# A change to a kernel

A Trainium2 kernel in raw Bass. Each change is traced through the code before it is run; then its result is given, and at the end why.

## The inputs

From the reference program:

~~~python
D_MODEL = 1024
BATCH = 1
SEQ = 1024
DEPTH = 2
DEC_BATCH = 8
DEC_SEQ = 4
PAST_LEN = 2048
PAGE_SIZE = 128
N_MIXERS = 4
GROUP_W = D_MODEL // N_MIXERS
HEAD_DIM = 64
N_HEADS = GROUP_W // HEAD_DIM
CONV_W = 3
DIL_PAIRS = ((128, 1), (512, 4), (2048, 16))
DIL_BLOCK = 128
MAX_WINDOW = 2048
DSA_TOPK = 256
DSA_QBLOCK = 128
IDX_HEADS = 4
IDX_DIM = 32
CHUNK = 128
GMLP_GROUPS = 4
ROPE_THETA = 500000.0
ROPE_FRAC = 4
D_FF = -(-8 * D_MODEL // (3 * 256)) * 256
EPS = 1e-6
SPLIT_SIZES = (GROUP_W,) * 9 + (IDX_HEADS * IDX_DIM, IDX_DIM, IDX_HEADS) + (GROUP_W,) * 2
PROJ_COLS = sum(SPLIT_SIZES)
ATTN_SCALE = HEAD_DIM ** -0.5
kernel_name = "hymba_conv_dilated_dsa_gmlp_step"
_drawn_inputs = setup_inputs
def setup_inputs(seed: int = 0) -> dict:
    key = jax.random.key(seed)
    ks = jax.random.split(key, 24)
    n_pages = PAST_LEN // PAGE_SIZE
    n_pool = (5 * DEC_BATCH * n_pages) // 4
    wb = min(MAX_WINDOW, PAST_LEN)
    def nrm(k, shape, s=1.0):
        return s * jax.random.normal(k, shape, jnp.float32)
    perm = jax.random.permutation(ks[8], n_pool)
    page_table = perm[:DEC_BATCH * n_pages].reshape(DEC_BATCH, n_pages).astype(jnp.int32)
    return {
        "x_prompt": nrm(ks[0], (BATCH, SEQ, D_MODEL)),
        "x_sample": nrm(ks[1], (DEC_BATCH, DEC_SEQ, D_MODEL)),
        "cache_conv_a": nrm(ks[2], (DEPTH, DEC_BATCH, CONV_W - 1, GROUP_W)),
        "cache_k_b": nrm(ks[3], (DEPTH, DEC_BATCH, wb, N_HEADS, HEAD_DIM)),
        "cache_v_b": nrm(ks[4], (DEPTH, DEC_BATCH, wb, N_HEADS, HEAD_DIM)),
        "cache_k_c": nrm(ks[5], (DEPTH, n_pool, PAGE_SIZE, N_HEADS, HEAD_DIM)),
        "cache_v_c": nrm(ks[6], (DEPTH, n_pool, PAGE_SIZE, N_HEADS, HEAD_DIM)),
        "cache_kidx_c": nrm(ks[7], (DEPTH, n_pool, PAGE_SIZE, IDX_DIM)),
        "page_table": page_table,
        "w_in": nrm(ks[9], (DEPTH, D_MODEL, PROJ_COLS), D_MODEL ** -0.5),
        "conv_w_a": nrm(ks[10], (DEPTH, CONV_W, GROUP_W), 0.5),
        "ln_g_d": 1.0 + nrm(ks[11], (DEPTH, GROUP_W), 0.05),
        "ln_b_d": nrm(ks[12], (DEPTH, GROUP_W), 0.02),
        "w_s_d": nrm(ks[13], (DEPTH, GMLP_GROUPS, CHUNK, CHUNK), CHUNK ** -0.5),
        "b_s_d": 1.0 + nrm(ks[14], (DEPTH, GMLP_GROUPS, CHUNK), 0.1),
        "w_o": nrm(ks[15], (DEPTH, D_MODEL, D_MODEL), D_MODEL ** -0.5),
        "w_gate": nrm(ks[16], (DEPTH, D_MODEL, D_FF), D_MODEL ** -0.5),
        "w_up": nrm(ks[17], (DEPTH, D_MODEL, D_FF), D_MODEL ** -0.5),
        "w_down": nrm(ks[18], (DEPTH, D_FF, D_MODEL), D_FF ** -0.5),
        "g_pre_mix": 1.0 + nrm(ks[19], (DEPTH, D_MODEL), 0.05),
        "g_post_mix": 1.0 + nrm(ks[20], (DEPTH, D_MODEL), 0.05),
        "g_pre_ffn": 1.0 + nrm(ks[21], (DEPTH, D_MODEL), 0.05),
        "g_post_ffn": 1.0 + nrm(ks[22], (DEPTH, D_MODEL), 0.05),
    }
def setup_inputs(seed=0):
    import zlib
    import numpy as np
    out = dict(_drawn_inputs(seed))
    spreads = {}
    factors = {'ln_b_d': 2.872}
    for name, (base, spread) in spreads.items():
        noise = np.random.default_rng([zlib.crc32(name.encode()), seed]).standard_normal(out[name].shape)
        drawn = base * np.exp(spread * noise) if base else spread * noise
        out[name] = __import__('jax').numpy.asarray(drawn.astype(out[name].dtype))
    for name, factor in factors.items():
        out[name] = (out[name] * factor).astype(out[name].dtype)
    return out
~~~

## The kernel

This version passes the check below. Parts that the changes do not touch are left out, as marked.

~~~python
from contextlib import ExitStack, contextmanager
import numpy as np
import concourse.bass as bass
from concourse import mybir
ALU = mybir.AluOpType
ACT = mybir.ActivationFunctionType
AX = mybir.AxisListType
F32 = mybir.dt.float32
BF16 = mybir.dt.bfloat16
I32 = mybir.dt.int32
F32R = mybir.dt.float32r
P = 128
D = 1024
DEPTH = 2
SEQ = 1024
DB, DT = 8, 4
# ... lines 17 to 24 left out
FF = 2816
# ... lines 26 to 29 left out
SLOTS = [7, 6, 3, 2, "s", 5, 4]
N_COUNTED = 4
MASKED = ["s", 7, 6, 5, 4, 3, 2]
KC = D // P
FC = FF // P
NS = DB * DT
TILES = SEQ // P + 1
PT = SEQ // P
T = SEQ + NS
TH = T // 3
# ... lines 40 to 61 left out
def tok(n):
    return P if n < PT else NS
def cols(n):
    return slice(n * P, n * P + tok(n))
# ... lines 66 to 127 left out
        c.nc, c.io, c.tag = nc, io, ""
# ... lines 129 to 162 left out
        c.ps = es.enter_context(nc.psum_tensor("ps", [P, NBANK, 512], F32))
        c.xpark = nc.dram_tensor("xpark", (P, KC * T), F32, kind="Internal").ap()
        c.apark = nc.dram_tensor("apark", (P, FC * T), F32, kind="Internal").ap()
        c.ident = sb("ident", [P, P])
        c.ones = sb("ones", [P, P])
        c.eps = sb("eps", [P, 1])
# ... lines 169 to 172 left out
        c.xT = sb("xT", [P, KC, T])
        c.act_at = nc.sbuf_base
        c.act_hi = sb("act_hi", [P, KC, T], F32R)
        c.hT = nc.alloc_sbuf_tensor_at("hT", [P, KC, T], F32, offset=c.act_at)
        c.m_at = nc.sbuf_base
# ... lines 178 to 193 left out
def load_x(c, st):
    nc, io, ps, xT, hT = c.nc, c.io, c.ps, c.xT, c.hT
# ... lines 196 to 211 left out
    with nc.Block() as block:
# ... lines 213 to 303 left out
        def _(dve):
# ... lines 305 to 320 left out
            for q in range(4):
                rows = slice(32 * q, 32 * q + 32)
# ... lines 323 to 347 left out
def early_buffers(c, sem):
    at = [PAGES_AT]
    def place(name, shape):
        t = c.nc.alloc_sbuf_tensor_at(name, shape, F32, offset=at[0])
        at[0] += 4 * int(np.prod(shape[1:]))
        return t
# ... lines 354 to 364 left out
    c.gains = c.nc.alloc_sbuf_tensor_at("gains", [P, 4, KC], F32, offset=GAINS_AT)
# ... lines 366 to 378 left out
    for dst, name in ((c.causal[:, :], "causal"), (c.rep_heads[:, :], "rep_heads"), (c.sum_heads[:, :], "sum_heads"), (c.new_ok[:, :], "new_ok"),
                      (c.bounds[:, :, :].rearrange("p q r -> p (q r)"), "count_bounds")):
# ... lines 381 to 401 left out
def mix_in(c, st):
    nc, io, ps, hT, l = c.nc, c.io, c.ps, c.hT, c.l
# ... lines 404 to 407 left out
    NSTAGE = 4
# ... lines 409 to 447 left out
    rows = {x: NS if x == "s" else P for x in SLOTS}
# ... lines 449 to 478 left out
    NU = len(units)
# ... lines 480 to 487 left out
    NCONST, NLATE = 16 * 6, 16 * 12
    CHUNK_AT = T0 + T1
    SAMPLE_AT = CHUNK_AT + len(chunks)
    SPREAD_AT = SAMPLE_AT + HC + 3
# ... lines 492 to 511 left out
    bank = [i % 2 if i < SPREAD_AT else (0, 1, 5, 6, 7)[(i - SPREAD_AT) % 5] for i in range(NU)]
    turn_bank = [2 if i + TURN_LAG < SPREAD_AT or r % 2 else 4 for r, i in enumerate(roping)]
    turned_before = [max((x for x in range(r) if turn_bank[x] == turn_bank[r]), default=None) for r in range(NTP)]
    before = [max((j for j in range(i) if bank[j] == bank[i]), default=None) for i in range(NU)]
# ... lines 516 to 521 left out
        return sum(units[roping[x]][0] in (IX, CK, BK) for x in range(r) if x % NSTAGE == e)
# ... lines 523 to 528 left out
    with nc.Block() as block:
# ... lines 530 to 580 left out
        def _(pe):
# ... lines 582 to 682 left out
            def gate(x):
# ... lines 684 to 689 left out
                for k in range(2):
                    if tiles[0] < PT:
                        out, bias = ps[:, 3, k * 2 * P:(k + 1) * 2 * P], b_pair[:, k, :, :].rearrange("p n t -> p (n t)")
                    else:
                        out = ps[:, 3, k * 2 * P:k * 2 * P + NS].rearrange("p (b t) -> p b t", b=DB)
                        bias = b_pair[:, k, 0, 0:DT].unsqueeze(1).to_broadcast([2, DB, DT])
# ... lines 696 to 745 left out
        def _(act):
            def unload(i):
                g, n, th = units[i]
                act.wait_ge(proj_done, i + 1)
                if g in ROWS:
# ... lines 751 to 755 left out
                    if i in rope_at:
# ... lines 757 to 762 left out
                        dst = stage[:m, r % NSTAGE, 0:w]
                    else:
                        w = GW
                        dst = c.vn[:m, n, :] if g == DV else c.v["c" if g == CV else "b"][:m, n, :]
# ... lines 767 to 802 left out
            def unturn(r):
# ... lines 804 to 806 left out
                dst = c.mT[:, c.chunk[x]:c.chunk[x] + 2, cols(n)] if g in (CQ, BQ) else c.kT[x][:, :, cols(n)]
# ... lines 808 to 1197 left out
def attend(c, st):
    nc, io, ps, l = c.nc, c.io, c.ps, c.l
# ... lines 1200 to 1214 left out
    S = sb("scores", [P, 2, 2, SEQ])
# ... lines 1216 to 1228 left out
    O_BANK, K_BANK, S_BANK = 4, 5, 7
# ... lines 1230 to 1234 left out
    QB = 4
# ... lines 1236 to 1243 left out
    NSLOT = len(slots)
# ... lines 1245 to 1247 left out
    items = [("k", *it) for it in kitems] + [("v", *it) for it in kitems]
    NQ = NK // QB
# ... lines 1250 to 1258 left out
    def loads_of(i):
        _, x, ci, a, nt, b = items[i]
        dst = slots[i % NSLOT].rearrange("p (t n) -> p t n", t=4)
        src = win[items[i][0]][b]
# ... lines 1263 to 1267 left out
        before = [j for j in range(i % NSLOT, i + 1, NSLOT)]
# ... lines 1269 to 1294 left out
    halves = [(Q, hf, j) for Q in range(NQ) for hf in range(2) for j in range(0, QB, 2)]
# ... lines 1296 to 1315 left out
    for _, todo in waiting:
# ... lines 1317 to 1357 left out
    with nc.Block() as block:
# ... lines 1359 to 1384 left out
        def _(pe):
# ... lines 1386 to 1429 left out
            def quad(Q, hf):
# ... lines 1431 to 1443 left out
                if u and hf and x == "c":
                    pe.wait_ge(q["rep_16"], 1)
                    pe.matmul(ps[:, S_BANK, 0:nt * P], rep_rows_16[:, :], c.mask_s[:, a * P:(a + nt) * P], start=False, stop=True,
                              skip_group_check=True).then_inc(q["qk"], 1)
# ... lines 1448 to 1456 left out
            def turn_probs(g):
# ... lines 1458 to 1465 left out
                bank = K_BANK + g % 2
# ... lines 1467 to 1534 left out
        def _(act):
# ... lines 1536 to 1549 left out
            def copy_keys(i, hf):
                Q, idx, dst, src = keys_of(i, hf)
# ... lines 1552 to 1563 left out
            def copy_probs(g):
                if g % 2:
                    return
                dst, src = probs_of(g)
# ... lines 1568 to 1593 left out
        def _(dve):
            spills = [0]
            def bias_scores(i):
                j, a, w = pieces[i]
                x, n, p = jobs[j]
                N = (n + 1) * P
# ... lines 1600 to 1604 left out
                bias = bias_b[:, SEQ - N + a:SEQ - N + a + w] if x == "b" else c.mask_c[:, mask_at(n)][:, a:a + w]
# ... lines 1606 to 1625 left out
            def copy_keys(i, hf):
                Q, idx, dst, src = keys_of(i + 1, hf)
# ... lines 1628 to 1651 left out
            def copy_probs(g):
                if g % 2 == 0:
                    return
                dst, src = probs_of(g)
# ... lines 1656 to 1675 left out
            def place_queries(x):
# ... lines 1677 to 1680 left out
                for hp in range(2):
                    for hl in range(2):
                        h = 2 * hp + hl
                        rows = slice(64 * hl, 64 * hl + 64)
# ... lines 1685 to 1729 left out
def channel(c, st):
    nc, io, ps, l, xT, mT, hT = c.nc, c.io, c.ps, c.l, c.xT, c.mT, c.hT
    xpark = c.xpark.rearrange("p (k t) -> p k t", k=KC)
    apark = c.apark.rearrange("p (f t) -> p f t", f=FC)
    of = lambda th: slice(th * TH, (th + 1) * TH)
    final = l == DEPTH - 1
    third = lambda a, th: a[:, :, of(th)]
    bank = lambda b: ps[:, b, 0:TH]
    def place(name, at, shape, dt=F32):
        assert at + 4 * int(np.prod(shape[1:])) <= SBUF_END
        return nc.alloc_sbuf_tensor_at(name + c.tag, shape, dt, offset=at)
# ... lines 1741 to 1748 left out
    gains = c.gains
    assert at_scr + 24 * TH <= GAINS_AT
    def y(th, k):
        return y_odd[:, k, :] if th == 1 else y_even[:, k, :] if k < 6 else y_even2[:, k - 6, :]
# ... lines 1753 to 1793 left out
    NQ = 2 * PAIRS
# ... lines 1795 to 1800 left out
    S, R, PB, V = half(0), half(2), half(4), half(6)
# ... lines 1802 to 1812 left out
    far_at = [S5_AT + 4 * FC * TH + 7168, S5_AT + 4 * FC * TH + 7168 + 4 * TH, c.m_at + 30720 + 4 * TH, c.m_at + 8 * TH,
              rest + 4 * FC * TH, rest + 4 * FC * TH + 4 * TH]
    d_hi = [place(f"a_hi{i}", S5_AT + 4 * TH * (6 + i) if i < NEAR else far_at[i - NEAR], [P, TH], F32R) for i in range(FC)]
    far_free = {18: 7 * NQ - 2, 19: 7 * NQ}
    d_lo = place("a_lo", rest, [P, FC, TH], F32R)
    GROUPS = ((0, 8), (8, 14), (14, 22))
    wd_lo_at = [over, S2_AT]
    HI0B_AT = S5_AT + 4 * FC * TH
    wd_hi_at = [(J3_LO_AT, HI0B_AT, HI0B_AT + 3072), tuple(S2_AT + 11264 + 512 * a for a, _ in GROUPS)]
    wd_raw = [place(f"wd_raw{s_}", a, [P, FC, P]) for s_, a in enumerate(wd_lo_at)]
    wd_lo = [place(f"wd_lo{s_}", a, [P, FC, P], F32R) for s_, a in enumerate(wd_lo_at)]
    wd_hi = [[place(f"wd_hi{s_}{g}", at[g], [P, b - a, P], F32R) for g, (a, b) in enumerate(GROUPS)] for s_, at in enumerate(wd_hi_at)]
    sq2, acc2 = place("down_sq", c.m_at + 4224, [P, 2, TH]), place("down_acc", c.m_at + 30720, [P, TH])
    rstd1, rstd2 = c.rstd_y, c.rstd_x
# ... lines 1827 to 1842 stand in the diff
    unit_bank = lambda n: n if n < 7 else (0, 1, 7, 2, 3)[n - 7]
    bank_user = lambda n: max((x for x in range(n) if unit_bank(x) == unit_bank(n)), default=None)
    n_of = {x: n for n, x in enumerate(seq)}
    up = lambda n: seq[n][0] % 2
    nth = [sum(up(x) == up(n) for x in range(n + 1)) for n in range(len(seq))]
    UPS = [n for n in range(len(seq)) if up(n)]
    s = lambda n: c.layer_sem(f"ch_{n}")
    x_in, x1_in, parked, w_in = ([s(f"{n}{i}") for i in range(m)] for n, m in (("x_in", 3), ("x1_in", 3), ("parked", 3), ("w_in", NPRE)))
# ... lines 1851 to 1857 stand in the diff
    w_hi_done, w_lo_done, mm, sg_done, mul = (s(n) for n in ("w_hi", "w_lo", "mm", "silu", "mul"))
    first_out = [s(f"first_out{i}") for i in range(3)]
# ... lines 1860 to 1865 left out
    d_hi_done, d_lo_done, f_used, w_used = (s(n) for n in ("a_hi", "a_lo", "f_used", "wd_used"))
    wd_in = [[s(f"wd_in{s_}{g}") for g in range(3)] for s_ in range(2)]
    wd_hi_done, wd_lo_pool, wd_lo_dve = (s(n) for n in ("wd_hi", "wd_lo_pool", "wd_lo_dve"))
# ... lines 1869 to 1876 stand in the diff
    wd_by_pool = [x for x in wd_his if x[1] < 2]
    wd_pool_nth = {x: i + 1 for i, x in enumerate(wd_by_pool)}
    def wait_f_used(eng, th, i):
        u = KC * th + KC - 1
        if i + 1 in (b for _, b in GROUPS):
            eng.wait_ge(w_used, 3 * u + group_of[i] + 1)
        else:
            eng.wait_ge(f_used, th * (FC - 3) + i + 1 - group_of[i])
    with nc.Block() as block:
        @block.sync
        def _(sp):
# ... lines 1888 to 1895 left out
            def first_park(u):
                j, th = seq[UPS[u]]
                sp.wait_ge(mul, u + 1)
                sp.dma_start(apark[:, j // 2, of(th)], a_raw[:, u % 3, :]).then_inc(first_out[u % 3], 16)
# ... lines 1900 to 1913 left out
            def load_down(u, g):
# ... lines 1915 to 1917 left out
                dst, src, done = wd_raw[u % 2], wd[:, :, (u % KC) * P:(u % KC + 1) * P], wd_in[u % 2][g]
# ... lines 1919 to 1946 left out
            sp.wait_ge(m_root, 6)
# ... lines 1948 to 1968 left out
            for x in range(NX + 4, FC - 2):
# ... lines 1970 to 1974 left out
            load_a(FC - 2)
            load_a(FC - 1)
            load_down(1, 1)
            load_down(1, 2)
# ... lines 1979 to 1990 stand in the diff
                if d == KC - 1:
                    for x in ahead[NX:NX + 4]:
                        load_a(x)
                if u + 2 < NU:
# ... lines 1995 to 1998 left out
                if u + 2 < NU:
# ... lines 2000 to 2004 left out
                if u == x1_at[0]:
# ... lines 2006 to 2008 left out
                for n in range(3):
                    if x1_at[n] <= u < x1_at[n] + 4:
# ... lines 2011 to 2018 stand in the diff
                    n = u // KC - 1
                    sp.wait_ge(x2_done, KC * (n + 1))
                    sp.dma_start(third(xpark, n), third(xT, n)).then_inc(c.x_parked, 16)
            if final:
# ... lines 2023 to 2029 stand in the diff
            load_index_constants(c, sp)
            sp.wait_ge(x1_in[2], 64)
        @block.tensor
        def _(pe):
            def terms(b, hi, lo, x_hi, x_lo, first, end):
                for i, (w, x) in enumerate(((hi, x_lo), (hi, x_hi), (lo, x_hi))):
                    ins = pe.matmul(bank(b), w, x, start=first and i == 0, stop=end and i == 2)
                return ins
            def add_up(rows, b, sem):
                pe.matmul(bank(b), c.ones[:, :], rows, start=True, stop=True).then_inc(sem, 1)
            def mix(d, k, th):
# ... lines 2041 to 2047 stand in the diff
                pe.wait_ge(m_root, 2 * th + 1)
                add_up(y(th, 0), 7, m_sum)
            for d in range(KC):
                pe.matmul(bank(d), wo_hi[:, 0, d * P:(d + 1) * P], act_hi[:, 0, of(0)], start=True, stop=False)
            pe.wait_ge(m_lo, 1)
            for d in range(KC):
                pe.matmul(bank(d), wo_hi[:, 0, d * P:(d + 1) * P], act_lo[:, 0, of(0)], start=False, stop=False)
            pe.wait_ge(wo_lo_done, 1)
            for d in range(KC):
                pe.matmul(bank(d), wo_lo[:, 0, d * P:(d + 1) * P], act_hi[:, 0, of(0)], start=False, stop=False)
            for k in range(1, KC):
                pe.wait_ge(wo_lo_done, k + 1)
                pe.wait_ge(m_lo, k + 1)
                for d in range(KC):
                    ins = mix(d, k, 0)
                    if k == KC - 1:
                        ins.then_inc(m_mm, 1)
# ... lines 2065 to 2071 stand in the diff
                        if d == 0:
                            pe.wait_ge(m_lo, KC * th + k + 1)
# ... lines 2074 to 2076 left out
                    ins.then_inc(m_mm, 1)
# ... lines 2078 to 2081 left out
            for n, (j, th) in enumerate(seq):
                user = bank_user(n)
# ... lines 2084 to 2090 stand in the diff
                    pe.wait_ge(mul if up(user) else sg_done, nth[user])
                if th == 0:
                    pe.wait_ge(w_lo_done, j + 1)
                for k in range(KC):
                    if j == 0:
                        pe.wait_ge(h_lo, KC * th + k + 1)
                    ins = terms(unit_bank(n), w_hi[j][:, k, :], w_lo[j][:, k, :], act_hi[:, k, of(th)], act_lo[:, k, of(th)], k == 0, k == KC - 1)
# ... lines 2098 to 2132 left out
            def sum_y(th):
                pe.wait_ge(d_add, (KC - 1) * (th + 1))
                pe.wait_ge(post, 4 * NQ)
                pe.wait_ge(d_root, th)
                add_up(acc2[:, :], 6, d_sum)
            def take_y(d):
                if d == 0:
                    pe.wait_ge(d_root, 2)
                pe.wait_ge(d_sq, 2 * KC + d + 1)
                pe.matmul(bank(6), c.ones[:, :], sq2[:, d % 2, :] if d else acc2[:, :], start=d == 0, stop=d == KC - 1).then_inc(d_taken, 1)
            def take_x(th, *ks):
                for k in ks:
                    if k == 0:
                        pe.wait_ge(post, 4 * NQ)
                        pe.wait_ge(x2_root, th)
                    pe.wait_ge(x2_sq, KC * th + k + 1)
# ... lines 2149 to 2172 stand in the diff
                if u < 6:
                    pe.wait_ge(a_mul if b < 4 else post, 4 * PAIRS - 3 + b // 2 if b < 4 else 4 * NQ - 1)
                else:
                    pe.wait_ge(y_done, u - 5)
                for i in range(FC):
# ... lines 2178 to 2184 left out
                    if d == 0:
                        pe.wait_ge(d_lo_done, FC * th + i + 1)
                    ins = terms(b, wd_hi[u % 2][g][:, i - a, :], wd_lo[u % 2][:, i, :], d_hi[i][:, :], d_lo[:, i, :], i == 0, i == FC - 1)
                    if i + 1 == end:
# ... lines 2189 to 2213 stand in the diff
                act.activation(act_hi[:, k, of(th)], mT[:, k, of(th)], ACT.Copy).then_inc(m_hi, 1)
            def keep(th, d):
                act.wait_ge(m_mm, KC * th + d + 1)
                if d == 0 and th:
                    act.wait_ge(m_sum, 2 * th - 1)
                if d >= 3:
                    act.wait_ge(m_add, (KC - 1) * th + d - 2)
# ... lines 2221 to 2227 stand in the diff
                    act.wait_ge(h_raw, KC * (r // 2)) if r > 1 else None
                act.activation(rstd[:, :], bank(7), ACT.Sqrt, bias=c.eps[:, 0:1], scale=1.0 / D).then_inc(m_root, 1)
            def square_x(th, *ks):
                for k in ks:
                    act.wait_ge(x_done, KC * th + k + 1)
                    act.activation(y(th, k), xT[:, k, of(th)], ACT.Square).then_inc(x_sq, 1)
            def split_h(th, *ks):
                for k in ks:
                    act.wait_ge(h_raw, KC * th + k + 1)
                    act.activation(act_hi[:, k, of(th)], xT[:, k, of(th)], ACT.Copy).then_inc(h_hi, 1)
            def split_w(j):
                act.wait_ge(w_in[j], 16)
                act.activation(w_hi[j][:, :, :], w_raw[j][:, :, :], ACT.Copy).then_inc(w_hi_done, 1)
            for k in range(1, KC):
                act.wait_ge(wo_in[k], 16)
                act.activation(wo_hi[:, k, :], wo_raw[:, k, :], ACT.Copy).then_inc(wo_hi_done, 1)
# ... lines 2244 to 2343 left out
            def round_down(u, g):
                a, b = GROUPS[g]
                act.wait_ge(wd_in[u % 2][g], (48 if g == 0 else 32) * (u // 2 + 1))
                act.activation(wd_hi[u % 2][g][:, :, :], wd_raw[u % 2][:, a:b, :], ACT.Copy).then_inc(wd_hi_done, 1)
            def round_a(th, *fs):
                for i in fs:
                    x = FC * th + i
                    act.wait_ge(x_ring_in[x // 2 % (NX // 2)], 32 * (x // NX + 1))
                    if th:
                        wait_f_used(act, th - 1, i)
                    elif i in far_free:
# ... lines 2355 to 2368 stand in the diff
                else:
                    act.wait_ge(d_taken, KC)
                act.activation(rstd1[:, :], bank(6), ACT.Sqrt, bias=c.eps[:, 0:1], scale=1.0 / D).then_inc(d_root, 1)
            def root_x(th):
# ... lines 2373 to 2375 left out
                act.activation(rstd2[:, :], bank(7), ACT.Sqrt, bias=c.eps[:, 0:1], scale=1.0 / D).then_inc(x2_root, 1)
            def square_x2(th, *ks):
# ... lines 2378 to 2390 stand in the diff
            round_a(0, *range(8))
            round_down(0, 1)
            round_a(0, *range(8, 12))
            round_down(0, 2)
            round_a(0, *range(12, FC - 2))
            round_down(1, 0)
            round_a(0, FC - 2, FC - 1)
            for u in range(NU):
                th, d = divmod(u, KC)
# ... lines 2400 to 2406 stand in the diff
                    round_a(th + 1, *range(8))
                if u == KC + 1:
                    root_y(0)
                if u == 2 * KC + 1:
                    root_y(1)
                if not final:
# ... lines 2413 to 2415 left out
                        square_x2(u // KC - 1, 4, 5, 6, 7)
                    if u == 2 * KC:
# ... lines 2418 to 2423 stand in the diff
                    round_a(th + 1, *range(8, 16))
                if u + 2 < NU:
                    round_down(u + 2, 0)
# ... lines 2427 to 2439 stand in the diff
                for d in ds:
                    pool.wait_ge(m_sq, KC * th + d + 1)
                    if d > 1:
                        pool.wait_ge(m_add, (KC - 1) * th + d - 1)
                    pool.tensor_tensor(acc[:, :], acc[:, :], sq[:, d % 2, :], ALU.add).then_inc(m_add, 1)
            def add_x(th, *ks):
                for k in ks:
                    pool.wait_ge(x_sq, KC * th + k + 1)
                    if k > 1:
                        pool.wait_ge(x_add, (KC - 1) * th + k - 1)
                    pool.tensor_tensor(y(th, 0), y(th, 0), y(th, k), ALU.add).then_inc(x_add, 1)
# ... lines 2451 to 2453 left out
            for k in range(KC):
                if k:
                    pool.wait_ge(wo_hi_done, k)
                pool.tensor_tensor(wo_lo[:, k, :], wo_raw[:, k, :], wo_hi[:, k, :].bitcast(F32), ALU.subtract).then_inc(wo_lo_done, 1)
# ... lines 2458 to 2483 left out
            for done in range(1, NP + 1):
# ... lines 2485 to 2489 left out
                if q and pos == 1:
                    pool.wait_ge(kept, 3 * q + 2)
                    pool.wait_ge(post, 4 * (q - 1) + 1)
                    pool.tensor_tensor(w_34[:, :], s3[:, :], s4[:, :], ALU.add).then_inc(w_34_done, 1)
                if q and pos == 2:
# ... lines 2495 to 2497 left out
                    pool.tensor_tensor(t2[:, :], w_34[:, :], s1[:, :], ALU.add).then_inc(t2_done, 1)
# ... lines 2499 to 2503 left out
            def add_y2(th, d):
                pool.wait_ge(d_sq, KC * th + d + 1)
                if d > 1:
                    pool.wait_ge(d_add, (KC - 1) * th + d - 1)
                pool.tensor_tensor(acc2[:, :], acc2[:, :], sq2[:, d % 2, :], ALU.add).then_inc(d_add, 1)
# ... lines 2509 to 2512 left out
            for u in range(NU):
# ... lines 2514 to 2516 left out
                if u + 1 < NU:
                    rest_of_down(u + 1, 1)
                if u + 2 < NU:
                    rest_of_down(u + 2, 0)
                if not final and u > 2 * KC and pages < DB * PAGES // 4:
                    if pages == 0:
                        pool.wait_ge(d_lo_done, 3 * FC)
                    for _ in range(min(6, DB * PAGES // 4 - pages)):
# ... lines 2525 to 2535 stand in the diff
                for k in range(KC):
                    if th or k:
                        dve.wait_ge(m_hi, KC * th + k)
                    dve.tensor_tensor(act_lo[:, k, of(th)], mT[:, k, of(th)], act_hi[:, k, of(th)].bitcast(F32), ALU.subtract).then_inc(m_lo, 1)
            def invert(r):
                dve.wait_ge(m_root, r)
                dve.reciprocal(rstd[:, :], rstd[:, :]).then_inc(m_inv, 1)
                dve.wait_ge(m_inv, r)
            def sum_comb(n):
                x, z, op = combs[n]
                dve.wait_ge(h_raw, (2 if n == "s5" else 3) * KC)
                dve.tensor_tensor(comb_raw[n][:, :, :] if n in s_at else comb_raw[n], x, z, op).then_inc(comb_sum, 1)
            dve.wait_ge(g_in, 64)
            for th in range(3):
                invert(2 * th + 1)
                dve.wait_ge(x_in[th], 16)
                for k in range(KC + 1):
                    if k < KC:
                        dve.scalar_tensor_tensor(out=y(th, k), in0=y(th, k), scalar=gains[:, 0, k:k + 1], in1=rstd[:, :],
                                                 op0=ALU.mult, op1=ALU.mult).then_inc(scaled, 1)
                    if k:
                        dve.wait_ge(scaled, KC * th + k)
                        dve.tensor_tensor(xT[:, k - 1, of(th)], xT[:, k - 1, of(th)], y(th, k - 1), ALU.add).then_inc(x_done, 1)
                if th == 2:
                    dve.wait_ge(x_add, 3 * (KC - 1))
# ... lines 2561 to 2662 left out
            dve.tensor_tensor(w_34[:, :], s3[:, :], s4[:, :], ALU.add).then_inc(w_34_done, 1)
            dve.wait_ge(kept, 3)
            dve.wait_ge(w_34_done, 1)
            dve.tensor_tensor(t2[:, :], w_34[:, :], s1[:, :], ALU.add).then_inc(t2_done, 1)
# ... lines 2667 to 2677 left out
            rest_of_a(0, 11)
            rest_of_down(0)
# ... lines 2680 to 2687 stand in the diff
                dve.wait_ge(d_inv, th + 1)
                dve.wait_ge(x1_in[th], 64)
            def invert_2(th):
                dve.wait_ge(x2_root, th + 1)
                dve.reciprocal(rstd2[:, :], rstd2[:, :]).then_inc(x2_inv, 1)
                dve.wait_ge(x2_inv, th + 1)
            def new_x(th, *ks):
# ... lines 2695 to 2702 stand in the diff
                for k in ks:
                    dve.scalar_tensor_tensor(out=hT[:, k, of(th)], in0=xT[:, k, of(th)], scalar=gains[:, 3, k:k + 1], in1=rstd2[:, :],
                                             op0=ALU.mult, op1=ALU.mult).then_inc(h_done, 1)
            for u in range(NU):
# ... lines 2707 to 2711 left out
                if u in (KC + 1, 2 * KC + 1):
                    invert_1(u // KC - 1)
                    new_x(u // KC - 1, 0, 1, 2, 3)
                if u in (KC + 2, 2 * KC + 2):
                    new_x(u // KC - 1, 4, 5, 6, 7)
                if not final:
# ... lines 2718 to 2725 left out
                if u + 1 < NU:
                    rest_of_down(u + 1)
                if d == KC - 1 and th < 2:
# ... lines 2729 to 2742 stand in the diff
_OUTS = [("y_prompt", (1, SEQ, D)), ("y_sample", (DB, DT, D)), ("p_conv_a", (DEPTH, 1, 2, GW)),
         ("p_k_b", (DEPTH, 1, SEQ, NH, HD)), ("p_v_b", (DEPTH, 1, SEQ, NH, HD)),
         ("p_k_c", (DEPTH, 1, SEQ, NH, HD)), ("p_v_c", (DEPTH, 1, SEQ, NH, HD)), ("p_kidx_c", (DEPTH, 1, SEQ, IXD)),
# ... lines 2746 to 2748 left out
def build(nc, shapes):
    io = {n: nc.dram_tensor(f"in_{n}", sh, dt, kind="ExternalInput").ap() for n, (sh, dt) in shapes.items()}
    for n, sh in _OUTS:
        io[n] = nc.dram_tensor(f"out_{n}", sh, F32, kind="ExternalOutput").ap()
# ... lines 2753 to 2762 left out
~~~

## The check

Each version is built for the chip and then run in the instruction-level simulator with its race detector on. The run must end, and the outputs must be finite and agree with the reference within bounds. A version can fail by a data race, a semaphore race, a deadlock, NaN or inf, wrong values, a read of memory that it has not written, or a refusal by the build. The simulator fills memory that was never written with NaN and refuses most reads of bytes that still belong to an earlier tile.

## Change 1, to the kernel above

~~~diff
--- before.py
+++ after.py
@@ -1827,16 +1827,30 @@
     NU = 3 * KC
     group_of = [next(g for g, (a, b) in enumerate(GROUPS) if a <= i < b) for i in range(FC)]
     assert HI0B_AT + 7168 <= GAINS_AT and rest + 4 * FC * TH <= over and at_scr + 640 + 4096 <= GAINS_AT
-    NYT, EARLY_Y = 8, 10
+    NYT, EARLY_Y = 8, 12
     yt = place("y_tok", PAGES_AT, [P, NYT, 512])
     assert 2048 * NYT <= 16 * T
-    y_halves = [(n, half_) for n in range(5) for half_ in range(2)] + [(n, half_) for half_ in range(2) for n in range(5, TILES)]
+    y_spans = [(n * P, n * P + P) for n in range(5)] + [(5 * P, 2 * TH)]
+    late_spans = [(2 * TH + P * t, min(2 * TH + P * t + P, T)) for t in range(3)]
+    NLATE = len(late_spans)
+    y_halves = [(span, half_) for span in y_spans for half_ in range(2)] + [(span, half_) for half_ in range(2) for span in late_spans]
     NYH = len(y_halves)
-    y_ready = [KC * ((n * P + tok(n) - 1) // TH) + 4 * half_ + 4 for n, half_ in y_halves]
-    y_bank = lambda i: 7 if i < EARLY_Y else (0, 1, 2, 3, 4, 5, 7, 6)[i - EARLY_Y]
-    y_by_dve = [i >= EARLY_Y + 4 and i % 2 == 0 for i in range(NYH)]
-    y_nth = [sum(y_by_dve[x] == y_by_dve[i] for x in range(i + 1)) for i in range(NYH)]
-    early_turns = {2 * KC + 1 + i: (2 * i, 2 * i + 1) for i in range(EARLY_Y // 2)}
+    x1_tok = [place(f"x1_tok{j}", c.act_at + 4 * T * j, [P, 512]) for j in range(2 * NLATE)]
+    rstd_tok = place("rstd_tok", c.m_at + 16 * TH + 4 * TH, [P, 4])
+    late_bank = (0, 1, 2, 3, 4, 7)
+    turns = {17: ("y", 0, 1, 2), 18: ("y", 3, "x", 0, 1), 19: ("y", 4, 5, 6), 20: ("y", 7, 8, 9), 21: ("y", 10, 11, "x", 2), 22: ("x", 3, 4, 5)}
+    early_turns = {}
+    for u_, plan in turns.items():
+        kinds, kind = [], None
+        for x in plan:
+            if isinstance(x, str):
+                kind = x
+            else:
+                kinds.append((kind, x))
+        early_turns[u_] = kinds
+    bank_7 = [x for u_ in sorted(early_turns) for x in early_turns[u_]]
+    bank_7_nth = {x: i for i, x in enumerate(bank_7)}
+    TURN_AT = (5, 12, 18)
     NPRE = 4
     seq = [(j, th) for ths in ((0, 1), (2,)) for j in range(NPRE) for th in ths]
     sources = [w[:, :, f * P:(f + 1) * P] for f in range(2) for w in (wg, wu)]
@@ -1851,7 +1865,7 @@
     wo_in = c.wo_in
     c.phase_sems.extend(wo_in)
     g_in = s("g_in")
-    wo_hi_done, wo_lo_done, m_hi, m_lo, m_mm, m_sq, y_kept, m_add, m_sum, m_root, m_inv, scaled, x_done, x_sq, x_add, h_raw, h_hi, h_lo = (
+    wo_hi_done, wo_lo_done, m_hi, m_lo, m_mm, m_sq, mix_kept, m_add, m_sum, m_root, m_inv, scaled, x_done, x_sq, x_add, h_raw, h_hi, h_lo = (
         s(n) for n in ("wo_hi", "wo_lo", "m_hi", "m_lo", "m_mm", "m_sq", "y_kept", "m_add", "m_sum", "m_root", "m_inv", "scaled", "x_done",
                        "x_sq", "x_add", "h_raw", "h_hi", "h_lo"))
     c.release_left()
@@ -1869,8 +1883,8 @@
     y_done, d_sq, d_add, d_taken, d_sum, d_root, d_inv, scaled2, x2_done, x2_sq, x2_sum, x2_root, x2_inv, h_done = (
         s(n) for n in ("y_done", "d_sq", "d_add", "d_taken", "d_sum", "d_root", "d_inv", "scaled2", "x2_done", "x2_sq", "x2_sum", "x2_root",
                        "x2_inv", "h_done"))
-    y_turned, y_kept_act, y_kept_dve = s("y_turned"), s("y_kept_act"), s("y_kept_dve")
-    last_x = s("last_x")
+    y_turned, y_kept, y_late_turned, y_late, rstd_tok_root, rstd_tok_done = (
+        s(n) for n in ("y_turned", "y_tile_kept", "y_late_turned", "y_late", "rstd_tok_root", "rstd_tok"))
     y_out = [s(f"y_out{i}") for i in range(NYT)]
     wd_his = [(0, 0), (0, 1), (0, 2), (1, 0)] + [x for u in range(NU) for x in ((u + 1, 1), (u + 1, 2), (u + 2, 0)) if x[0] < NU]
     wd_hi_nth = {x: i + 1 for i, x in enumerate(wd_his)}
@@ -1979,12 +1993,17 @@
             for which in range(4):
                 sp.wait_ge(a_out[which], 16 * PAIRS)
             def store_y(i):
-                (n, half_), m = y_halves[i], tok(y_halves[i][0])
+                (a, b), half_ = y_halves[i]
                 w = slice(512 * half_, 512 * half_ + 512)
-                sp.wait_ge(y_kept_dve if y_by_dve[i] else y_kept_act, y_nth[i])
-                dst = io["y_prompt"][0, n * P:n * P + m, w] if n < PT else io["y_sample"].rearrange("b t d -> (b t) d")[:, w]
-                sp.dma_start(dst, yt[:m, i % NYT, :]).then_inc(y_out[i % NYT], 16)
-            x1_at = (3, 9, 17)
+                if i < EARLY_Y:
+                    sp.wait_ge(y_kept, bank_7_nth["y", i] + 1)
+                else:
+                    sp.wait_ge(y_late, i - EARLY_Y + 1)
+                mid = min(b, SEQ)
+                sp.dma_start(io["y_prompt"][0, a:mid, w], yt[:mid - a, i % NYT, :]).then_inc(y_out[i % NYT], 16)
+                if b > SEQ:
+                    sp.dma_start(io["y_sample"].rearrange("b t d -> (b t) d")[:, w], yt[mid - a:b - a, i % NYT, :]).then_inc(y_out[i % NYT], 16)
+            x1_at = (3, 9, 13 if final else 17)
             for u in range(NU):
                 th, d = divmod(u, KC)
                 ahead = [FC * (th + 1) + i for i in range(FC)] if th < 2 else []
@@ -2011,8 +2030,9 @@
                         k = slice(2 * (u - x1_at[n]), 2 * (u - x1_at[n]) + 2)
                         sp.dma_start(hT[:, k, of(n)], xpark[:, k, of(n)]).then_inc(x1_in[n], 16)
                 if final and u in early_turns:
-                    for i in early_turns[u]:
-                        store_y(i)
+                    for kind, i in early_turns[u]:
+                        if kind == "y":
+                            store_y(i)
                 if not final and u == 20:
                     load_columns(c, sp, 0, l + 1)
                 if not final and u in (11, 19):
@@ -2023,7 +2043,7 @@
                 for i in range(EARLY_Y, NYH):
                     store_y(i)
                 for i in range(NYT):
-                    sp.wait_ge(y_out[i], 16 * len(range(i, NYH, NYT)))
+                    sp.wait_ge(y_out[i], 16 * sum(1 + (y_halves[x][0][1] > SEQ) for x in range(i, NYH, NYT)))
                 return
             sp.wait_ge(w_used, 3 * NU)
             load_columns(c, sp, 1, l + 1)
@@ -2041,7 +2061,7 @@
                 return terms(d, wo_hi[:, k, d * P:(d + 1) * P], wo_lo[:, k, d * P:(d + 1) * P], act_hi[:, k, of(th)], act_lo[:, k, of(th)], k == 0, k == KC - 1)
             def mix_sum_1(th):
                 pe.wait_ge(m_add, (KC - 1) * (th + 1))
-                pe.wait_ge(y_kept, KC * (th + 1))
+                pe.wait_ge(mix_kept, KC * (th + 1))
                 add_up(acc[:, :], 7, m_sum)
             def mix_sum_2(th):
                 pe.wait_ge(x_add, (KC - 1) * (th + 1))
@@ -2065,7 +2085,7 @@
             for th in (1, 2):
                 for d in range(KC):
                     pe.wait_ge(m_sq, KC * (th - 1) + d + 1)
-                    pe.wait_ge(y_kept, KC * (th - 1) + d + 1)
+                    pe.wait_ge(mix_kept, KC * (th - 1) + d + 1)
                     if d == 7:
                         pe.wait_ge(m_root, 2 * th)
                     for k in range(KC):
@@ -2084,7 +2104,7 @@
                 if user is None:
                     d = unit_bank(n)
                     pe.wait_ge(m_sq, 2 * KC + d + 1)
-                    pe.wait_ge(y_kept, 2 * KC + d + 1)
+                    pe.wait_ge(mix_kept, 2 * KC + d + 1)
                     if d == 7:
                         pe.wait_ge(m_root, 6)
                 else:
@@ -2149,24 +2169,36 @@
                     ins = pe.matmul(bank(7), c.ones[:, :], hT[:, k, of(th)], start=k == 0, stop=k == KC - 1)
                     if k == KC - 1:
                         ins.then_inc(x2_sum, 1)
-            def turn_y(*halves):
-                for i in halves:
-                    n, half_ = y_halves[i]
-                    m = tok(n)
-                    if y_ready[i] <= 2 * KC:
-                        pe.wait_ge(x2_done, y_ready[i])
-                    else:
-                        pe.wait_ge(x2_done, 2 * KC + (y_ready[i] - 2 * KC) // 2)
-                        pe.wait_ge(last_x, (y_ready[i] - 2 * KC) // 2)
-                    if i >= EARLY_Y:
-                        pe.wait_ge(y_done, NU)
-                    if y_bank(i) == 7 and i:
-                        pe.wait_ge(y_kept_act, min(i, EARLY_Y))
-                    if y_bank(i) == 6:
-                        pe.wait_ge(d_root, 3)
-                    for q in range(4):
-                        ins = pe.transpose(ps[:m, y_bank(i), q * P:(q + 1) * P], xT[:, 4 * half_ + q, cols(n)], c.ident[:, :])
-                    ins.then_inc(y_turned, 1)
+            def take_tok(d):
+                if d == 0:
+                    pe.wait_ge(d_root, 2)
+                pe.wait_ge(d_sq, 2 * KC + d + 1)
+                for t, (a, b) in enumerate(late_spans):
+                    rows = (sq2[:, d % 2, :] if d else acc2)[:, a - 2 * TH:b - 2 * TH]
+                    ins = pe.matmul(ps[:b - a, 6, t:t + 1], rows, c.ones[:, 0:1], start=d == 0, stop=d == KC - 1, skip_group_check=True)
+                ins.then_inc(d_taken, 1)
+            def turn_early(kind, i):
+                nth_7 = bank_7_nth[kind, i]
+                if nth_7:
+                    pe.wait_ge(y_kept, nth_7)
+                (a, b), half_ = y_halves[i if kind == "y" else EARLY_Y + i]
+                if kind == "y":
+                    pe.wait_ge(x2_done, KC * ((b - 1) // TH) + 4 * half_ + 4)
+                else:
+                    pe.wait_ge(x1_in[2], 64)
+                for q in range(4):
+                    src = (xT if kind == "y" else hT)[:, 4 * half_ + q, a:b]
+                    ins = pe.transpose(ps[:b - a, 7, q * P:(q + 1) * P], src, c.ident[:, :])
+                ins.then_inc(y_turned, 1)
+            def turn_late(j, qs):
+                (a, b), half_ = y_halves[EARLY_Y + j]
+                for q in qs:
+                    pe.wait_ge(y_done, 2 * KC + 4 * half_ + q + 1)
+                    if q == 0 and late_bank[j] == 7:
+                        pe.wait_ge(y_kept, len(bank_7))
+                    ins = pe.transpose(ps[:b - a, late_bank[j], q * P:(q + 1) * P], xT[:, 4 * half_ + q, a:b], c.ident[:, :])
+                    if q == 3:
+                        ins.then_inc(y_late_turned, 1)
             for u in range(NU):
                 th, d = divmod(u, KC)
                 b = u % 6
@@ -2189,25 +2221,28 @@
                         ins.then_inc(w_used, 1)
                     elif d == KC - 1:
                         ins.then_inc(f_used, 1)
-                    if final and u in early_turns and i == FC // 2:
-                        turn_y(early_turns[u][0])
+                    if final and u in early_turns and i in TURN_AT:
+                        turn_early(*early_turns[u][TURN_AT.index(i)])
+                    if final and u == NU - 2 and i in TURN_AT:
+                        turn_late(TURN_AT.index(i), range(4))
+                    if final and u == NU - 1 and i in TURN_AT:
+                        turn_late(NLATE + TURN_AT.index(i), range(3))
                 if (th, d) == (1, 0):
                     sum_y(0)
                 if (th, d) == (2, 0):
                     sum_y(1)
                 if th == 2 and d >= 2:
-                    take_y(d - 2)
+                    take_tok(d - 2) if final else take_y(d - 2)
                 if final:
-                    if u in early_turns:
-                        turn_y(early_turns[u][1])
                     continue
                 for x, at in ((0, KC + 4), (1, 2 * KC + 3)):
                     if at <= u < at + 3:
                         take_x(x, *((0, 1), (2, 3, 4), (5, 6, 7))[u - at])
             for d in range(KC - 2, KC):
-                take_y(d)
+                take_tok(d) if final else take_y(d)
             if final:
-                turn_y(*range(EARLY_Y, NYH))
+                for j in range(NLATE, 2 * NLATE):
+                    turn_late(j, (3,))
         @block.scalar
         def _(act):
             def split_m(th, k):
@@ -2221,7 +2256,7 @@
                 act.activation(sq[:, d % 2, :] if d else acc[:, :], bank(d), ACT.Square).then_inc(m_sq, 1)
                 if (th, d) == (0, 0):
                     act.wait_ge(m_lo, 3 * KC)
-                act.activation(y(th, d), bank(d), ACT.Copy).then_inc(y_kept, 1)
+                act.activation(y(th, d), bank(d), ACT.Copy).then_inc(mix_kept, 1)
             def root(r):
                 act.wait_ge(m_sum, r)
                 if r % 2:
@@ -2355,14 +2390,18 @@
                         act.wait_ge(p_mm, far_free[i])
                     act.activation(d_hi[i][:, :], x_ring[:, x % NX, :], ACT.Copy).then_inc(d_hi_done, 1)
             def square_y(th, d):
-                act.wait_ge(y_done, KC * th + d + 1)
+                if final and th == 2:
+                    act.wait_ge(w_used, 3 * (KC * th + d + 1))
+                else:
+                    act.wait_ge(y_done, KC * th + d + 1)
                 if d == 0 and th:
                     act.wait_ge(d_sum, th)
                 if th == 2 and d >= 3:
                     act.wait_ge(d_taken, d - 1)
                 elif d >= 3:
                     act.wait_ge(d_add, (KC - 1) * th + d - 2)
-                act.activation(sq2[:, d % 2, :] if d else acc2[:, :], xT[:, d, of(th)], ACT.Square).then_inc(d_sq, 1)
+                src = bank((KC * th + d) % 6) if final and th == 2 else xT[:, d, of(th)]
+                act.activation(sq2[:, d % 2, :] if d else acc2[:, :], src, ACT.Square).then_inc(d_sq, 1)
             def root_y(th):
                 if th < 2:
                     act.wait_ge(d_sum, th + 1)
@@ -2378,13 +2417,17 @@
                 for k in ks:
                     act.wait_ge(x2_done, KC * th + k + 1)
                     act.activation(hT[:, k, of(th)], xT[:, k, of(th)], ACT.Square).then_inc(x2_sq, 1)
-            def keep_y(*halves):
-                for i in halves:
-                    m = tok(y_halves[i][0])
+            def keep_early(kind, i):
+                (a, b), _ = y_halves[i if kind == "y" else EARLY_Y + i]
+                if kind == "y":
                     if i >= NYT:
                         act.wait_ge(y_out[i % NYT], 16 * (i // NYT))
-                    act.wait_ge(y_turned, i + 1)
-                    act.activation(yt[:m, i % NYT, :], ps[:m, y_bank(i), :], ACT.Copy).then_inc(y_kept_act, 1)
+                    elif i == 0:
+                        act.wait_ge(d_lo_done, 3 * FC)
+                else:
+                    act.wait_ge(x2_done, 2 * KC)
+                act.wait_ge(y_turned, bank_7_nth[kind, i] + 1)
+                act.activation((yt[:, i % NYT, :] if kind == "y" else x1_tok[i])[:b - a, :], ps[:b - a, 7, :], ACT.Copy).then_inc(y_kept, 1)
             act.wait_ge(t_lo_done, NP)
             round_down(0, 0)
             act.wait_ge(p_mm, NP - 3)
@@ -2400,7 +2443,7 @@
                 if u:
                     square_y(*divmod(u - 1, KC))
                 if final and u - 1 in early_turns:
-                    keep_y(early_turns[u - 1][1])
+                    keep_early(*early_turns[u - 1][2])
                 if u + 1 < NU:
                     round_down(u + 1, 1)
                 if d == KC - 1 and th < 2:
@@ -2418,6 +2461,8 @@
                         root_x(0)
                     if u == 2 * KC + 6:
                         root_x(1)
+                if final and u in early_turns:
+                    keep_early(*early_turns[u][0])
                 if u + 1 < NU:
                     round_down(u + 1, 2)
                 if d == KC - 1 and th < 2:
@@ -2427,13 +2472,13 @@
                 if d == KC - 1 and th < 2:
                     round_a(th + 1, *range(16, FC))
                 if final and u in early_turns:
-                    if u == 2 * KC + 1:
-                        act.wait_ge(d_lo_done, 3 * FC)
-                    keep_y(early_turns[u][0])
+                    keep_early(*early_turns[u][1])
             square_y(2, KC - 1)
-            root_y(2)
             if final:
-                keep_y(*(i for i in range(EARLY_Y, NYH) if not y_by_dve[i]))
+                act.wait_ge(d_taken, KC)
+                act.activation(rstd_tok[:, 0:NLATE], ps[:, 6, 0:NLATE], ACT.Sqrt, bias=c.eps[:, 0:1], scale=1.0 / D).then_inc(rstd_tok_root, 1)
+            else:
+                root_y(2)
         @block.gpsimd
         def _(pool):
             def add_y(th, *ds):
@@ -2525,11 +2570,6 @@
                         gather_index_page(c, pool, pages, c.rows_next)
                         pages += 1
             assert final or pages == DB * PAGES // 4
-            if final:
-                pool.wait_ge(x1_in[2], 64)
-                for k in range(0, KC, 2):
-                    pool.wait_ge(scaled2, 2 * KC + k + 1)
-                    pool.tensor_tensor(xT[:, k, of(2)], xT[:, k, of(2)], hT[:, k, of(2)], ALU.add).then_inc(last_x, 1)
         @block.vector
         def _(dve):
             for th in range(3):
@@ -2680,8 +2720,12 @@
             rest_of_a(0, *range(12, FC))
             def finish(u):
                 th, d = divmod(u, KC)
-                dve.wait_ge(w_used, 3 * (u + 1))
-                dve.tensor_copy(xT[:, d, of(th)], bank(u % 6)).then_inc(y_done, 1)
+                if final and th == 2:
+                    dve.wait_ge(d_sq, 2 * KC + d + 1)
+                    dve.tensor_scalar(xT[:, d, of(th)], bank(u % 6), gains[:, 2, d:d + 1], None, ALU.mult).then_inc(y_done, 1)
+                else:
+                    dve.wait_ge(w_used, 3 * (u + 1))
+                    dve.tensor_copy(xT[:, d, of(th)], bank(u % 6)).then_inc(y_done, 1)
             def invert_1(th):
                 dve.wait_ge(d_root, th + 1)
                 dve.reciprocal(rstd1[:, :], rstd1[:, :]).then_inc(d_inv, 1)
@@ -2695,8 +2739,6 @@
                 for k in ks:
                     dve.scalar_tensor_tensor(out=xT[:, k, of(th)], in0=xT[:, k, of(th)], scalar=gains[:, 2, k:k + 1], in1=rstd1[:, :],
                                              op0=ALU.mult, op1=ALU.mult).then_inc(scaled2, 1)
-                    if final and th == 2 and k % 2 == 0:
-                        continue
                     dve.wait_ge(scaled2, KC * th + k + 1)
                     dve.tensor_tensor(xT[:, k, of(th)], xT[:, k, of(th)], hT[:, k, of(th)], ALU.add).then_inc(x2_done, 1)
             def next_h(th, *ks):
@@ -2729,14 +2771,16 @@
                     rest_of_a(th + 1, *range(8, FC))
             finish(NU - 1)
             if final:
-                invert_1(2)
-                new_x(2, *range(KC))
-                for i in range(NYH):
-                    if y_by_dve[i]:
-                        m = tok(y_halves[i][0])
-                        dve.wait_ge(y_out[i % NYT], 16 * (i // NYT))
-                        dve.wait_ge(y_turned, i + 1)
-                        dve.tensor_copy(yt[:m, i % NYT, :], ps[:m, y_bank(i), :]).then_inc(y_kept_dve, 1)
+                dve.wait_ge(rstd_tok_root, 1)
+                dve.reciprocal(rstd_tok[:, 0:NLATE], rstd_tok[:, 0:NLATE]).then_inc(rstd_tok_done, 1)
+                dve.wait_ge(rstd_tok_done, 1)
+                for j in range(2 * NLATE):
+                    i, t = EARLY_Y + j, j % NLATE
+                    (a, b), _ = y_halves[i]
+                    dve.wait_ge(y_out[i % NYT], 16 * (i // NYT))
+                    dve.wait_ge(y_late_turned, j + 1)
+                    dve.scalar_tensor_tensor(out=yt[:b - a, i % NYT, :], in0=ps[:b - a, late_bank[j], :], scalar=rstd_tok[:b - a, t:t + 1],
+                                             in1=x1_tok[j][:b - a, :], op0=ALU.mult, op1=ALU.add).then_inc(y_late, 1)
 _INS = ["x_prompt", "x_sample", "cache_conv_a", "cache_k_b", "cache_v_b", "cache_k_c", "cache_v_c", "cache_kidx_c", "page_table",
         "w_in", "conv_w_a", "ln_g_d", "ln_b_d", "w_s_d", "b_s_d", "w_o", "w_gate", "w_up", "w_down",
         "g_pre_mix", "g_post_mix", "g_pre_ffn", "g_post_ffn"]
~~~

### Trace

1. The hunks, in order.
 - Setup: `EARLY_Y` 12, `y_spans`, `late_spans`, `x1_tok`, `rstd_tok`, `late_bank`, `turns`, `TURN_AT`.
 - `y_kept` becomes `mix_kept`, with its waits. New semaphores are `y_kept`, `y_late_turned`, `y_late`, `rstd_tok_root`, `rstd_tok_done`; `last_x` goes.
 - SP: `store_y` by spans, `x1_at` 13 in the final layer, a new drain count.
 - PE: `take_tok` (bank 6, columns 0 to 2), `turn_early` (bank 7), `turn_late` (banks 0, 1, 2, 3, 4, 7).
 - ACT: `square_y` reads the PSUM unit bank; `keep_early`; a root on `rstd_tok`.
 - Pool: the last-third add is removed.
 - DVE: `finish` scales by the gain; a late fused scale and add.

2. Shapes. T = 1056, TH = 352, 2·TH = 704. `y_spans` has five spans of 128 and (640, 704), so 12 halves, matching `EARLY_Y`. `late_spans` are (704, 832), (832, 960), (960, 1056): three, and NYH = 18. For the last, `mid` = 1024, so rows 0 to 63 go to the prompt and 64 to 95 to the sample, which is 32 rows. Halves 14 and 17 carry two DMAs and are last on slots 6 and 1; the drain counts them. The counts agree.

3. New buffers. `x1_tok[j]` covers columns 0 to 511 of row j of `hT`, hence thirds 0 and 1 only. `keep_early` for "x" waits `x2_done` 16, after the adds that read those thirds, while the transposes read third 2. No bytes clash. `sq2` spans m_at+4224 to 7040, and `rstd_tok` begins at 7040. Who else uses those 16 bytes stands partly in left-out lines; no printed placement overlaps them.

4. Does the bank 7 chain close? `bank_7` has 18 entries in the order of PE issue; each turn waits for the previous copy through `y_kept`, and each copy waits `y_turned`. At u = 17, i = 5 the first turn's `x2_done` need is at most 4, and a later one needs 8·1+8 = 16 for span (640, 704) at u = 21. Thirds 0 and 1 are finished at u = 10 and u = 18 on DVE, so there is no cycle. The third copy of a unit sits in the next ACT trip, and PE only needs it at the following unit. SP's store of that copy comes after `load_down` for u+2, so loads still move. No hang.

5. Slots in `yt`: half 12 waits `y_out[4]` 16, half 16 waits `y_out[0]` 32 (stores 0 and 8). Those are full multiples of 16 for one slot, as needed. Closed.

6. `finish` and `square_y` in the last third both read bank u%6. DVE waits `d_sq` 2·8+d+1, so ACT's read precedes it, and `y_done` covers both readers. Unit 22 waits `y_done` 17, releasing bank 4 of unit 16. Gain first, then the per-token rstd, gives the same product as before, and `gains[:, 2, d:d+1]` is a legal per-partition scalar.

7. `take_tok`: does the sum in bank 6 survive? The three column groups are open together, and each is issued at d = 0 with `start=d == 0`. t = 0 writes column 0, then t = 1 starts and, as the Trainium skill's PSUM page states, clears the written-bits of the whole 2 KiB bank over the quadrants it writes, not the data. t = 2 does so again for three quadrants. At d = 1 the t = 0 matmul has no start and finds its bits clear, so it overwrites. The d = 0 square, which `acc2` alone holds, is lost for all of span 0 and for partitions 0 to 95 of span 1; span 2 keeps it. About one eighth of the mean square is gone, so rstd is about 7 percent too large for those tokens. `skip_group_check=True` stops no chip behaviour. This yields finite wrong values at the end.

8. `turn_late` and the unit banks. At u = 22, j = 0, 1, 2 go to banks 0, 1, 2, last used by units 18, 19, 20.
 - Units 18 and 19: unit 21's last weight group is made by DVE in `rest_of_down(u + 1)`; the loop's `finish(u - 1)` line is left out, but `finish(NU - 1)` after the loop fits it standing earlier in the trip. That orders `finish(19)`.
 - Unit 20: the turn is at i = 18, inside group (14, 22), whose DVE half for unit 22 likewise follows `finish(20)`. The PE waits on those weights lie in left-out lines.

9. At u = 23, i = 5, j = 3 goes to bank 3, used by unit 21 (21 % 6 = 3). Its q = 0 waits `y_done` 2·8 + 4 + 0 + 1 = 21, which means `finish(20)`. The read of bank 3 by `finish(21)` raises `y_done` to 22, and only q = 1 waits for that. Does something else order it?
 - The unit's own wait is `y_done` 18.
 - `take_tok(4)` waits `d_sq` 21.
 - i = 5 lies in group (0, 8), whose low half is made by Pool (`x[1] < 2`). The DVE-made group for unit 23 starts at i = 14.
 - The last bank 7 turn waits for a copy in ACT's trip 22, which follows `square_y` of unit 21. That orders the ACT read, but not DVE, whose `finish(21)` waits for that square and then signals nobody PE has waited on.
 So the q = 0 transpose writes bank 3 columns 0 to 127 while DVE's read of columns 0 to 351 has no order against it. The PSUM page asks for semaphore guarding by bank × quadrant.

10. j = 4 at i = 12 goes to bank 4 of unit 22. By then j = 3 has waited up to `y_done` 23, so that bank is free. j = 5 waits `y_kept` 18. The tails wait `y_done` 24. The same question closes here, unlike for j = 3.

11. Weighing. Two faults stand: the lost first term in bank 6, certain in value but seen only when outputs are compared, and the unordered write to bank 3, which lies in the instruction order itself and would be met during the run. In time DVE would normally be done by then, so the data may survive, but no wait says so. A detector that goes by order is expected to stop at bank 3; if an unprinted wait orders it, wrong values in the late tokens follow. The forecast is a data race first.

Verdict before the run: it fails with a data race (chance of passing: 4 in 100).

### Result

The version failed with a data race.

~~~text
PsumBankConflict: PSUM bank conflict (core 0): PE WRITE(ps) and the earlier DVE READ(ps) both use PSUM bank 3, partitions 0-31, and nothing orders them: the earlier instruction is DVE instruction #3216 and engine PE is only synchronized with DVE instructions through #3215.
Prior Instruction I-36735 : DVE TensorScalarPtr wait:S[ch_d_sq_1]>=22 out=[dt.float32@xT_set+5984:[[8448, 128], [1, 352]]] in=[dt.float32@ps_set+1536:[[4096, 128], [1, 352]], dt.float32@gains_57_set+21:[[32, 128], [1, 1]]] op0=AluOpType.mult reverse0=False op1=AluOpType.bypass reverse1=False apply_transpose=False is_tensor_scalar_addr=False is_scalar_tensor_tensor=False is_tensor_tensor_scan=False negate_second_output=False  update:S[ch_y_done_1]++1
Current Instruction I-33394 :  PE Matmult wait:S[ch_y_done_1]>=21 out=[dt.float32@ps_set+1536:[[4096, 128], [1, 128]]] in=[dt.float32@ident_set:[[128, 128], [1, 128]], dt.float32@xT_set+4928:[[8448, 128], [1, 128]]] start_tensor_calc=True stop_tensor_calc=True is_transpose=True tile_size=(128, 128) tile_position=(0, 0) 
~~~

## Trying a fix

Step 9 found it: the PE transpose with `ch_y_done_1`>=21 overwrites bank 3 while DVE #3216, `finish(21)`, is unordered. Its first wait must be 22, and each reused unit bank needs its reader's count. Step 7 found the lost bank 6 term; only the first column may start.

~~~diff
--- before.py
+++ after.py
@@ -2176,5 +2176,5 @@
                 for t, (a, b) in enumerate(late_spans):
                     rows = (sq2[:, d % 2, :] if d else acc2)[:, a - 2 * TH:b - 2 * TH]
-                    ins = pe.matmul(ps[:b - a, 6, t:t + 1], rows, c.ones[:, 0:1], start=d == 0, stop=d == KC - 1, skip_group_check=True)
+                    ins = pe.matmul(ps[:b - a, 6, t:t + 1], rows, c.ones[:, 0:1], start=d == 0 and t == 0, stop=d == KC - 1, skip_group_check=True)
                 ins.then_inc(d_taken, 1)
             def turn_early(kind, i):
@@ -2194,5 +2194,6 @@
                 (a, b), half_ = y_halves[EARLY_Y + j]
                 for q in qs:
-                    pe.wait_ge(y_done, 2 * KC + 4 * half_ + q + 1)
+                    freed = 2 * KC + late_bank[j] + 3 if q == 0 and late_bank[j] < 6 else 0
+                    pe.wait_ge(y_done, max(2 * KC + 4 * half_ + q + 1, freed))
                     if q == 0 and late_bank[j] == 7:
                         pe.wait_ge(y_kept, len(bank_7))
~~~

Banks 0 to 4 now wait for counts 19 to 23, the finishes of units 18 to 22. Count 22 was already awaited one transpose later, so bank 3 gains no cycle. In bank 6 the first start covers all four quadrants, so the other columns overwrite once and then add. The risks are the earlier wait for unit 20 at bank 2, whose DVE lines are partly left out, and a hidden clash on `rstd_tok`. Passing looks likely. Chance of passing: 84 in 100.

The patched version passed the check.

The run confirms that the bank 3 race is gone and the outputs are in bounds; the patched version was not run on a chip. The waits cure the race, giving up any overlap of the first transpose with `finish(21)`. Count 23 for bank 4 is redundant after j = 3. Counts for banks 0 to 2 may repeat orders that rest on left-out lines. The bank 6 hunk was not tested alone, so this run proves no need for it.

## Why change 1 failed

Two engines' accesses to one PSUM bank and quadrant must be ordered, even where one has been given the data that it reads; the message applies this rule. Before the change, `turn_y` held every late half behind `pe.wait_ge(y_done, NU)`, so all the unit banks had been read.

The Trainium skill's PSUM page says that the chip neither arbitrates nor stalls: an overlap raises `PSUM_COLLISION` and spoils reads. Whether the timing overlaps was not run.

The trace in hindsight. Step 9 decided it, naming bank 3, unit 21 and the missing count; the message confirms all of these.

The wrong values that steps 7 and 11 forecast are not shown by any run. The first run stopped at bank 3, and the patched version orders bank 3 and changes the bank 6 starts together. By the PSUM page the mechanism in step 7 holds on the chip: the t = 1 and t = 2 starts clear the bits of the columns before them in the quadrants that they write, so the d = 0 term of those columns is lost there.

Steps 3 and 8 leaned on left-out lines. No conflict at banks 0 to 2 preceded the stop, though step 8's orderings remain unprinted.

To carry over. When a PSUM bank is reused for a new purpose, check that some wait, direct or through other engines, puts the first write of the reuse after the earlier accesses of other engines to the same bank and quadrants, and not only after the producer of the new operand.
